# A change to a kernel

A Trainium2 kernel in Tile. Each change is traced through the code before it is run; then its result is given, and at the end why.

## The inputs

From the reference program:

~~~python
D_MODEL = 1024
BATCH = 1
SEQ = 256
DEPTH = 1
HEAD_DIM = 64
N_HEADS_FOX = 8
N_HEADS_MOBA = 8
FOX_WIDTH = N_HEADS_FOX * HEAD_DIM
MOBA_WIDTH = N_HEADS_MOBA * HEAD_DIM
MIX_WIDTH = FOX_WIDTH + MOBA_WIDTH
IN_WIDTH = 3 * FOX_WIDTH + 3 * MOBA_WIDTH + N_HEADS_FOX
Q_BLOCK = 128
MOBA_BLOCK = 256
MOBA_TOPK = 3
MOBA_Q_CHUNK = 64
NUM_BUCKETS = 32
MAX_DISTANCE = 128
N_EXPERTS = 32
TOP_K = 4
D_EXPERT = D_MODEL
SWIGLU_LIMIT = 7.0
SWIGLU_ALPHA = 1.702
EXPERT_ROW_BLOCK = 128
RMS_EPS = 1e-6
D_FF = 2816
F_GROUPS = 4
F_GROUP_CH = 128
F_WIDTH = F_GROUPS * F_GROUP_CH
DA_HEADS = 4
DA_HEAD_DIM = 64
DA_V_DIM = 2 * DA_HEAD_DIM
QK_WIDTH = DA_HEADS * 2 * DA_HEAD_DIM
V_WIDTH = DA_HEADS * DA_V_DIM
GATE_WIDTH = 2 * D_MODEL
IN_WIDTH_2 = F_WIDTH + 2 * QK_WIDTH + V_WIDTH + GATE_WIDTH
REL_BUCKETS = 32
REL_MAX_DIST = 128
NORM_EPS = 1e-6
SUBLN_EPS = 1e-5
_drawn_inputs = setup_inputs
def setup_inputs(seed=0):
    out = dict(first_inputs(seed))
    for name, value in second_inputs(seed + 1).items():
        if name != "x":
            out[name + "_2"] = value
    return out
def setup_inputs(seed=0):
    import zlib
    import numpy as np
    out = dict(_drawn_inputs(seed))
    spreads = {}
    factors = {'g_post_ffn': 3.39,
     'b_router': 2.841,
     'b_gate_up': 8.0,
     'b_down': 8.0,
     'ffn1_norm_2': 6.884,
     'mix_norm_2': 4.402,
     'lambda_q2_2': 37.52,
     'lambda_k2_2': 200.0,
     'subln_g_2': 179.325,
     'ffn2_norm_2': 29.562,
     'final_norm_2': 22.516,
     'rel_bias_2': 7.101,
     'lambda_k1_2': 4.118}
    for name, (base, spread) in spreads.items():
        noise = np.random.default_rng([zlib.crc32(name.encode()), seed]).standard_normal(out[name].shape)
        drawn = base * np.exp(spread * noise) if base else spread * noise
        out[name] = jnp.asarray(drawn.astype(out[name].dtype))
    for name, factor in factors.items():
        out[name] = (out[name] * factor).astype(out[name].dtype)
    return out
~~~

## The kernel

This version passes the check below. Parts that the changes do not touch are left out, as marked.

~~~python
import numpy as np
from contextlib import ExitStack
import concourse.bass as bass
import concourse.tile as tile
from concourse import mybir
import concourse._compat as _compat
def _quiet(msg, *args, **kwargs):
    pass
_compat.warn_once_per_call_stack = _quiet
_compat.log.warn_once_per_call_stack = _quiet
try:
    bass.log.warn_once_per_call_stack = _quiet
# ... lines 13 to 20 left out
OP = mybir.AluOpType
ET = mybir.EngineType
PSUM = bass.MemoryType.PSUM
AX = mybir.AxisListType
T, D, KD = 256, 1024, 8
NE, SL = 32, 64
# ... lines 27 to 39 left out
def _consts():
    p = np.arange(128)
    ident = np.eye(128)
    ones = np.ones((128, 128))
# ... lines 44 to 50 left out
    c1 = np.concatenate([ident, ones, iota, sel3, sel4], axis=1).astype(np.float32)
# ... lines 52 to 57 left out
    for g, (a, b) in enumerate(((0, 5), (2, 3), (1, 5), (2, 4))):
        r = slice(8 * g, 8 * g + 8)
# ... lines 60 to 78 left out
def build(tc, A, out, dbg=None):
# ... lines 80 to 85 left out
    def open_ring(n):
        cm = tc.tile_pool(name=f"ring{len(rings)}", bufs=1, reuse_waits="tile")
        rings.append({"pool": cm.__enter__(), "cm": cm, "slots": [None] * n})
# ... lines 89 to 101 left out
    ident, ones, iota, sel3 = c1[:, 0:128], c1[:, 128:256], c1[:, 256:384], c1[:, 384:416]
# ... lines 103 to 107 left out
    def add(key, src, cols=4096, parts=128):
        plan.append((key, src, cols, parts))
# ... lines 110 to 118 left out
    for e in range(NE):
# ... lines 120 to 131 left out
    plan_ffn("ffn1")
    for j in (1, 2, 3, 0):
        add(("win2", j), A["win2"][j])
    for j in (4, 5, 6, 7):
        add(("win2", j), A["win2"][j])
    add(("wf",), A["wf"])
    add(("wa",), A["wa"])
    for j in range(2):
        add(("wout2", j), A["wout2"][j])
    plan_ffn("ffn2")
    index = {it[0]: i for i, it in enumerate(plan)}
    tiles = {}
    state = {"issued": 0, "done": {}}
    first2 = index["ffn1", "gu", 0]
    last_e = index["gu", NE - 1, 0]
    second_e = index["dn", 1, 0]
    def fill():
        while state["issued"] < len(plan):
            i = state["issued"]
            key, src, cols, parts = plan[i]
            if src is None:
                state["small"]()
                state["issued"] += 1
                continue
            free = [(state["done"].get(c, 0) if c is not None else -1, r, n)
                    for r, rg in enumerate(rings[:1 if i >= first2 else 2 if i >= last_e else 4 if i >= second_e else 5])
                    for n, c in enumerate(rg["slots"]) if c is None or c in state["done"]]
            if not free:
                return
            _, r, n = min(free)
            rings[r]["slots"][n] = i
            t = rings[r]["pool"].tile([128, 4096], F32, name=f"ring{n}")
# ... lines 164 to 170 stand in the diff
    def chunk(key):
        return tiles[index[key]]
    def release(key):
        i = index[key]
        tiles.pop(i)
        state["done"][i] = len(state["done"])
        fill()
    def split(pool, src, shape, tag, bufs, pattern=None):
        hi = pool.tile(shape, F32R, name=tag + "h", bufs=bufs)
        lo = pool.tile(shape, F32R, name=tag + "l", bufs=bufs)
        nc.scalar.activation(hi, src, AF.Copy)
        nc.vector.tensor_tensor(lo, src, hi.bitcast(F32), op=OP.subtract)
        return hi, lo
    class Stream:
        def __init__(self, pool, pieces, bufs):
            self.pool, self.pieces, self.bufs = pool, pieces, bufs
            self.made, self.used, self.t = 0, 0, {}
        def _make(self, n):
            while self.made < min(n, len(self.pieces)):
                key, view, last = self.pieces[self.made]
                if key and index[key] not in tiles:
                    return
                src = view(chunk(key) if key else None)
                hi = self.pool.tile([128, 512], F32R, name="wh", bufs=self.bufs)
                lo = self.pool.tile([128, 512], F32R, name="wl", bufs=self.bufs)
                dh = hi
                dl = lo
                if len(src.shape) == 3:
                    dh = hi[:, :].rearrange("p (k n) -> p k n", k=src.shape[1])
                    dl = lo[:, :].rearrange("p (k n) -> p k n", k=src.shape[1])
                nc.scalar.activation(dh, src, AF.Copy)
                nc.vector.tensor_tensor(dl, src, dh.bitcast(F32), op=OP.subtract)
                if last:
# ... lines 204 to 210 left out
        def ahead(self, n=None):
            self._make(self.used + (self.bufs - 1 if n is None else n))
    def cols(key, kk=KD, tiles_=4):
        out_ = []
        for j in range(tiles_):
            for h in range(kk // 4):
                out_.append((key, lambda c, j=j, h=h: c.rearrange("p (k n) -> p k n", k=kk)[
                    :, 4 * h:4 * h + 4, 128 * j:128 * j + 128], j == tiles_ - 1 and h == kk // 4 - 1))
# ... lines 219 to 238 left out
    LNEXP = "natural_log_exp_and_others"
    nc.scalar.preload_act_table_set(LNEXP)
# ... lines 241 to 243 left out
    ps = fs.enter_context(tc.tile_pool(name="psa", bufs=2, space=PSUM))
    fp = ExitStack()
    pw = fp.enter_context(tc.tile_pool(name="pw", bufs=1, side="right"))
# ... lines 247 to 255 left out
    wr = keep.tile([128, KD, NE], F32, name="wr")
# ... lines 257 to 285 left out
    for c in range(2):
        p = ps.tile([128, 512], F32, name="mm")
        for i in range(4):
            nc.tensor.matmul(p[:, 128 * i:128 * i + 128], lhsT=sg[:, 4 * c + i:4 * c + i + 1].to_broadcast([128, 128]),
                             rhs=ident, start=True, stop=True, skip_group_check=True)
# ... lines 291 to 300 left out
    def ada_rows(j, r, tag="sc"):
# ... lines 302 to 308 left out
        if r == 0:
            ada_row[0] = pa.tile([128, 256], F32, name="row", bufs=1)
            nc.scalar.activation(ada_row[0], p, AF.Copy)
        else:
            nc.vector.tensor_add(ada_row[0], ada_row[0], p)
    def ada_sum(n, dst, b, row=None, tag="sc", bufs=2):
# ... lines 315 to 319 left out
        nc.vector.tensor_add(dst, pm[:, :, 0:n], b)
    def sumsq_tile(pool, pst, src, k, n=KD, eng="act"):
        sq = pool.tile([128, T], F32, name="sq", bufs=3)
        nc.scalar.activation(sq, src, AF.Square)
        nc.tensor.matmul(pst, lhsT=ones, rhs=sq, start=(k == 0), stop=(k == n - 1), skip_group_check=True)
    pss = ps.tile([128, T], F32, name="sc", bufs=2)
    for k in range(KD):
        sumsq_tile(pa, pss, xT[:, k], k)
    ada_rows(0, 0)
    def newton():
        ada_cols(0, 0, 8)
        return pa.tile([128, T], F32, name="sq", bufs=3)
    rs = rstd_of(pa, pss, D, 1e-6, newton)
# ... lines 333 to 341 left out
    ws = Stream(pw, pieces, 4)
    first = [ps.tile([128, 2, T], F32, name="vv", bufs=2) for _ in range(2)]
    first += [ps.tile([128, 2, T], F32, name="mm") for _ in range(2)]
    def first_products(n, k):
        wh, wl = ws.get()
        for j in range(4):
            s = slice(128 * j, 128 * j + 128)
# ... lines 349 to 364 left out
    def high(k):
        ht[k] = pa.tile([128, T], F32, name="sq", bufs=3)
        nc.scalar.activation(ht[k], xr[:, k], AF.Identity, bias=mod[:, k:k + 1], scale=gm[:, k:k + 1])
        nc.scalar.activation(hh[:, k], ht[k], AF.Copy)
    def low(k):
        (nc.gpsimd if k else nc.vector).tensor_tensor(hl[:, k], ht.pop(k), hh[:, k].bitcast(F32), op=OP.subtract)
    def ahead(n):
        ws.ahead(min(n, 16 - ws.used))
    P = first_products
    seq = [(normed, 0), (normed, 1), (shift, 0), (scale, 0), (high, 0), (low, 0), (ahead, 1), (scale, 1), (high, 1),
           (low, 1), (ahead, 2)]
    seq += [(normed, k) for k in range(2, 6)] + [(ahead, 4), (P, 0, 0), (normed, 6), (normed, 7)]
    for q in range(4):
# ... lines 378 to 384 left out
        seq += [(P, 0, k + 1), (P, 1, k), (P, 1, k + 1), (ahead, 4)]
# ... lines 386 to 415 left out
    def proj_tile(st, p, bh, bl, kk=KD):
        for h in range(kk // 4):
            wh, wl = st.get()
            for i in range(4):
                k = 4 * h + i
                s = slice(128 * i, 128 * i + 128)
                mm3(p, wh[:, s], wl[:, s], bh[:, k], bl[:, k], k == 0, k == kk - 1)
            st.ahead()
    def proj_tok(st, p, bh, bl, between=None):
        for k in range(KD):
# ... lines 426 to 428 left out
            for tt in range(2):
                s = slice(128 * tt, 128 * tt + 128)
                mm3(p[tt], bh[:, k, s], bl[:, k, s], wh, wl, k == 0, k == KD - 1)
            st.ahead()
        return p
    bg = keep.tile([128, 3072], BF, name="bg")
    def expert_bias(i):
        b = chunk(("bexp",)) if i < 8 else None
        s, r = zip(*((slice(384 * j, 384 * j + 384), rest[:, 384 * (j % 4):384 * (j % 4) + 384])
                     for j in (i, i - 1, i - 3)))
        if i < 8:
            nc.scalar.activation(bg[0:96, s[0]], b[0:96, s[0]], AF.Copy)
            nc.gpsimd.tensor_tensor(r[0][0:64], b[0:64, s[0]], bg[0:64, s[0]], op=OP.subtract)
        if 1 <= i < 9:
            nc.scalar.activation(bg[0:64, s[1]], r[1][0:64], AF.Copy)
# ... lines 444 to 448 left out
    def q_tile(n, j):
        p = ps.tile([128, T], F32, name="mm")
        proj_tile(ws, p, hh, hl)
        nc.scalar.activation(qT[n][:, j], p, AF.Copy, scale=0.125)
    def k_tile(n, j):
        p = ps.tile([128, T], F32, name="mm")
        proj_tile(ws, p, hh, hl)
        nc.vector.tensor_copy(kT[n][:, j], p)
    proj_out("a")
    for j in range(2):
        nc.vector.tensor_copy(kT["a"][:, 2 * j:2 * j + 2], first[2 + j])
        nc.scalar.activation(qT["a"][:, 2 * j:2 * j + 2], first[j], AF.Copy, scale=0.125)
    for j in range(4):
        nc.gpsimd.tensor_copy(wf[:, :, 8 * j:8 * j + 8], wf8)
    ws.ahead()
    pf = ps.tile([128, T], F32, name="mm")
    proj_tile(ws, pf, hh, hl)
    z = pf8.tile([32, T], F32, name="z")
    az = pa.tile([32, T], F32, name="sq", bufs=3)
# ... lines 468 to 476 left out
    def cum_of(hd):
        cum[hd] = pf8.tile([32, T], F32R, name="cumS", bufs=2)
        nc.scalar.activation(cum[hd], cum["A"], AF.Copy, scale=sel32[0:32, hd:hd + 1])
    def forget_a():
        p = ps.tile([128, 2, 32], F32, name="sc", bufs=2)
        for tt in range(2):
            nc.tensor.transpose(p[:, tt], z[:, 128 * tt:128 * tt + 128], ident[0:32, 0:32])
        nc.vector.tensor_copy(lfT, p)
    def forget_b():
        pc = ps.tile([32, T], F32, name="sc", bufs=2)
        for tt in range(2):
            nc.tensor.matmul(pc, lhsT=lfT[:, tt], rhs=tri[:, T * tt:T * tt + T], start=(tt == 0), stop=(tt == 1))
        hi = pa.tile([32, T], F32R, name="sq", bufs=3)
        lo = pa.tile([32, T], F32, name="sq", bufs=3)
        t = pa.tile([32, T], F32, name="sq", bufs=3)
        cum["A"] = pf8.tile([32, T], F32, name="z")
        nc.scalar.activation(hi, pc, AF.Copy)
# ... lines 494 to 506 left out
    for tt, p in enumerate(proj_tok(ws, [ps.tile([128, 512], F32, name="mm") for _ in range(2)], hh, hl, between)):
# ... lines 508 to 511 left out
    def scores(h):
# ... lines 513 to 521 left out
        for i, nk in enumerate((128, 256)):
            qs = slice(128 * i, 128 * i + 128)
# ... lines 524 to 528 left out
    def soft(h):
# ... lines 530 to 535 left out
        for i, (c0, c1_, b0) in enumerate(((0, 128, 128), (128, 384, 0))):
# ... lines 537 to 543 left out
    def trans(h):
        s, _ = PT[h]
        pt = ps.tile([128, 384], F32, name="pt", bufs=1)
        for i in range(3):
            nc.tensor.transpose(pt[:, 128 * i:128 * i + 128], s[:, 128 * i:128 * i + 128], ident)
        st_[h] = pa.tile([128, 384], F32, name="st", bufs=2)
        if h % 2 or h > 7:
            nc.scalar.activation(st_[h], pt, AF.Copy)
        else:
            nc.vector.tensor_copy(st_[h], pt)
    def pv(h):
# ... lines 555 to 561 left out
        o = slice(64 * (h % 2), 64 * (h % 2) + 64)
# ... lines 563 to 570 left out
    def mixT(j, tag="sc", bufs=2):
        _, mx = pmix.pop(j)
        pt = ps.tile([128, T], F32, name=tag, bufs=bufs)
        for i in range(2):
            nc.tensor.transpose(pt[:, 128 * i:128 * i + 128], mx[:, i], ident)
        nc.scalar.activation(mh[:, j], pt, AF.Copy)
        nc.vector.tensor_tensor(ml[:, j], pt, mh[:, j].bitcast(F32), op=OP.subtract)
    proj_out("b")
    for h in range(8):
# ... lines 580 to 596 left out
        if h < 2:
            for k in range(4 * h, 4 * h + 4):
                if k == 4 * h + 2:
                    soft(h)
                wh, wl = ws.get()
                for tt in range(2):
                    t_ = slice(128 * tt, 128 * tt + 128)
                    mm3(pvb[tt], hh[:, k, t_], hl[:, k, t_], wh, wl, k == 0, k == 7)
                ws.ahead()
        elif h < 4:
            q_tile("b", 2 * h - 3)
        elif h < 7:
# ... lines 609 to 629 left out
    def out_products(n):
        for _ in range(n):
            k, c, tt = units.pop(0)
            if tt == 0:
                piece[c] = ws.get()
            wh, wl = piece[c]
            s = slice(128 * tt, 128 * tt + 128)
            mm3(wacc[c, tt], mh[:, k, s], ml[:, k, s], wh, wl, k == 0, k == KD - 1)
            if tt == 1:
                ws.ahead()
# ... lines 640 to 642 left out
    def modulation():
# ... lines 644 to 648 left out
        gain_["w"] = pa.tile([128, KD, NE], F32, name="wrg")
# ... lines 650 to 652 left out
    def along(dst, col, tag="sc", bufs=2, cs=(0, 1)):
        for c in cs:
            p = ps.tile([128, 512], F32, name=tag, bufs=bufs)
            for i in range(4):
                nc.tensor.matmul(p[:, 128 * i:128 * i + 128], lhsT=col[:, 4 * c + i:4 * c + i + 1].to_broadcast(
                    [128, 128]), rhs=ident, start=True, stop=True, skip_group_check=True)
            if dst[0] is None or c and dst[1] is None:
                dst[c] = p
            elif len(dst) == 2:
                nc.scalar.activation(dst[c], p, AF.Copy)
            else:
                for i in range(2):
                    nc.scalar.activation(dst[2 * c + i], p[:, 256 * i:256 * i + 256], AF.Copy)
# ... lines 666 to 673 left out
    def logits_sum(dst, row):
        nc.tensor.matmul(dst, lhsT=row, rhs=sel3, start=True, stop=True, skip_group_check=True)
    for h in range(8, 17):
# ... lines 677 to 699 left out
        if h == 13:
            gtmb = pa.tile([128, D], F32, name="csb")
        if h in (13, 14):
            along([gtmb[:, 0:512], gtmb[:, 512:1024]], gtm, cs=(h - 13,))
        if h == 14:
            lgc = pa.tile([128, NE], F32, name="lgc")
            p = ps.tile([128, NE], F32, name="sc", bufs=2)
# ... lines 707 to 710 left out
        if h == 15:
            xt = pa.tile([128, 2, D], F32, name="qkb")
            nc.scalar.dma_start(xt, A["x"])
            lgk = keep.tile([128, KD, NE], F32, name="wr")
            xw = lgk[:, 4:6]
            p = logits_rows(slice(0, T), "sc", 2)
            r = pa.tile([128, T], F32, name="sq", bufs=3)
            nc.vector.tensor_copy(r, p)
        if h == 16:
            p = ps.tile([128, 2, NE], F32, name="sc", bufs=2)
# ... lines 721 to 744 left out
    def squares(tt, c, src):
        junk = pa.tile([128, 512], BF, name="row", bufs=1)
        nc.scalar.activation(junk, src, AF.Square, scale=1.0 / 32.0, accum_out=ssq[:, tt, c:c + 1])
    def rstd1(dst, tt):
        r, v, n = (t[:, tt:tt + 1] for t in (dst, rv, rn))
# ... lines 750 to 752 left out
    def newton(dst, tt):
        r, v, n = (t[:, tt:tt + 1] for t in (dst, rv, rn))
# ... lines 755 to 757 left out
    h2t = keep.tile([128, 2, D], F32, name="bias8")
    lg, mk = lgk[:, 0:2], lgk[:, 2:4]
    def half(c):
        return slice(512 * c, 512 * c + 512)
# ... lines 762 to 765 left out
    def turned(tt, src):
        for c in range(2):
            p = flip[tt, c] = ps.tile([128, 4, 128], F32, name=("mm", "vv")[tt], bufs=2)
            for i in range(4):
                k = 4 * c + i
                nc.tensor.transpose(p[:, i], src[:, tt, 128 * k:128 * k + 128], ident)
    def taken(tt, eng):
        for c in range(2):
            d, p = xT[:, 4 * c:4 * c + 4, 128 * tt:128 * tt + 128], flip.pop((tt, c))
            if eng[c] == "a":
                nc.scalar.activation(d, p, AF.Copy)
# ... lines 777 to 782 left out
    def gain_h2(tt):
        for i in range(4):
            s = slice(256 * i, 256 * i + 256)
            nc.gpsimd.tensor_mul(h2t[:, tt, s], xt[:, tt, s], gfb[i])
    gfb = [pa.tile([128, 256], F32, name="mix", bufs=4) for _ in range(4)]
    pl = ps.tile([128, 2, NE], F32, name="mix", bufs=1)
    posm = keep.tile([128, 2, NE], F32, name="posm")
    gate = keep.tile([128, 2, NE], F32, name="gate")
    cnt = keep.tile([1, NE + 1], I32, name="cnt")
# ... lines 792 to 795 left out
    lrow = pa.tile([128, T], F32, name="sq", bufs=3)
    def logits_of(tt):
        t = slice(128 * tt, 128 * tt + 128)
# ... lines 799 to 841 left out
    rows = [pa.tile([128, 256], F32, name="sq", bufs=3) for _ in range(2)]
    for i in range(2):
        nc.scalar.activation(rows[i], pa_[:, 256 * i:256 * i + 256], AF.Copy)
    for tt in range(2):
        nc.vector.scalar_tensor_tensor(lg[:, tt], lg[:, tt], rs2[:, tt:tt + 1], lgc, op0=OP.mult, op1=OP.add)
    m8 = pa.tile([128, 2, 8], F32, name="m8")
    lr = pa.tile([128, 2, NE], F32, name="lr")
    nm2 = keep.tile([128, 2], F32, name="nm2")
    gs = keep.tile([128, 2], F32, name="gs")
    for tt in range(2):
# ... lines 852 to 856 left out
    pp = ps.tile([128, 2, NE], F32, name="mm", bufs=2)
    nc.tensor.matmul(pp[:, 0], lhsT=strict, rhs=mk[:, 0], start=True, stop=True, skip_group_check=True)
    nc.tensor.matmul(pp[:, 1], lhsT=ones, rhs=mk[:, 0], start=True, stop=False, skip_group_check=True)
    nc.tensor.matmul(pp[:, 1], lhsT=strict, rhs=mk[:, 1], start=False, stop=True, skip_group_check=True)
    pcnt = ps.tile([1, NE], F32, name="mm", bufs=2)
    for tt in range(2):
        nc.tensor.matmul(pcnt, lhsT=ones[:, 0:1], rhs=mk[:, tt], start=(tt == 0), stop=(tt == 1))
# ... lines 864 to 868 left out
    for tt in range(2):
        nc.vector.tensor_scalar(S0[:, tt], iota[:, 0:SL], posm[:, tt, 0:1], None, op0=OP.is_equal)
    h2_rows(1)
    dump("h2t", h2t)
    nc.vector.tensor_copy(cnt[:, 0:NE], pcnt)
    nc.vector.tensor_reduce(cnt[:, NE:NE + 1], pcnt, axis=AX.X, op=OP.max)
    turned(1, xt)
    taken(1, "aa")
    dump("x1", xT)
    pm = ps.tile([128, 4, 2], F32, name="mix", bufs=1)
    for i in range(4):
        nc.tensor.matmul(pm[:, i], lhsT=rows[i // 2][:, 128 * (i % 2):128 * (i % 2) + 128], rhs=sel4[:, 0:2], start=True,
                         stop=True, skip_group_check=True)
    p = ps.tile([128, 4, 128], F32, name="pt", bufs=1)
    for tt in range(2):
        for k in range(KD):
            nc.tensor.matmul(p[:, k % 4, 64 * (k // 4):64 * (k // 4) + 64], lhsT=h2t[:, tt, 128 * k:128 * k + 128],
                             rhs=S0[:, tt], start=(tt + k == 0), stop=(tt == 1), skip_group_check=True)
    nc.vector.tensor_add(m_, pm, b_)
    nc.vector.tensor_mul(gtf, mod[:, 40:48], V("g_post_ffn"))
    dump("posm", posm)
    fa.close()
    keep2 = ctx.enter_context(tc.tile_pool(name="keep2", bufs=1, side="right", reuse_waits="tile"))
    fm = ExitStack()
    pe = fm.enter_context(tc.tile_pool(name="pe", bufs=1, side="right", reuse_waits="tile"))
    xe = pe.tile([128, 4, 128], F32, name="xe", bufs=2)
    nc.scalar.activation(xe, p, AF.Copy)
    fs.close()
    ps = fm.enter_context(tc.tile_pool(name="pse", bufs=1, space=PSUM, reuse_waits="tile"))
    big = ExitStack()
    pacc = big.enter_context(tc.tile_pool(name="pacc", bufs=1, space=PSUM, side="right", reuse_waits="tile"))
    acc2 = [pacc.tile([128, 2, T], F32, name=f"acc{i}") for i in range(4)]
    acc = [acc2[k // 2][:, k % 2] for k in range(KD)]
    sel = pe.tile([128, NE], BF, name="sel")
    nc.vector.tensor_copy(sel, sel3)
    def slots(e, r, pair=None, S=None):
        z, nb = ("z", 1) if r else ("", 2)
        po = posm[:, :, e]
        if r:
# ... lines 908 to 916 stand in the diff
            nc.vector.tensor_scalar(pair[:, tt, c], iota[:, c], po[:, tt:tt + 1], gate[:, tt, e:e + 1],
                                    op0=OP.is_equal, op1=OP.mult)
        return S, pair
    def gather(S):
        p = ps.tile([128, 512], F32, name="rot", bufs=2)
        for tt in range(2):
            for h in range(2):
                nc.tensor.matmul(p[64 * h:64 * h + 64], lhsT=S[:, tt], rhs=h2t[:, tt, 512 * h:512 * h + 512],
                                 start=(tt == 0), stop=(tt == 1), skip_group_check=True)
        x = pe.tile([128, 512], F32, name="glu", bufs=1)
        nc.scalar.activation(x, p, AF.Copy)
# ... lines 928 to 939 stand in the diff
        nc.sync.dma_start(w, src)
        return w
    def gate_up(e, xe, r=0, hook=None):
        pg = ps.tile([128, 512], F32, name="h", bufs=2)
        pl_ = ps.tile([128, 512], F32, name="h", bufs=2)
# ... lines 945 to 958 stand in the diff
                        wk = w[:, kk, 1024 * i:1024 * i + 1024]
                    x = xe[:, k % 4, 64 * (k // 4):64 * (k // 4) + 64]
                    for hf in range(2):
                        nc.tensor.matmul(p[64 * hf:64 * hf + 64], lhsT=x, rhs=wk[:, 512 * hf:512 * hf + 512],
                                         start=False, stop=(k == KD - 1), skip_group_check=True)
            if hook:
                hook(j)
        g = pe.tile([128, 512], F32, name="glu", bufs=1)
# ... lines 967 to 976 stand in the diff
        for j in range(4):
# ... lines 978 to 984 stand in the diff
        lse = sel[0:96, e:e + 1].to_broadcast([96, SL])
        for oh_ in range(2):
            c = 2048 + 512 * oh_
            nc.tensor.matmul(py[64 * oh_:64 * oh_ + 64], lhsT=lse, rhs=bg[0:96, c:c + 512], start=True, stop=False,
                             skip_group_check=True)
        for c in range(2):
            w = None if r else chunk(("dn", e, c)).rearrange("p (k f) -> p k f", k=4)
            for j in range(4):
                if r:
                    wk = again(A["w_down"][e, 512 * c + 128 * j:512 * c + 128 * j + 128, :])
                else:
                    wk = w[:, j]
                for oh_ in range(2):
                    nc.tensor.matmul(py[64 * oh_:64 * oh_ + 64], lhsT=at[:, j, 64 * c:64 * c + 64],
                                     rhs=wk[:, 512 * oh_:512 * oh_ + 512], start=False, stop=(c == 1 and j == 3),
                                     skip_group_check=True)
        if r:
# ... lines 1002 to 1017 stand in the diff
            for oh_ in range(2):
                nc.tensor.matmul(acc[4 * oh_ + dd], lhsT=y[64 * oh_:64 * oh_ + 64, 128 * dd:128 * dd + 128],
                                 rhs=s[64 * oh_:64 * oh_ + 64, :], start=False, stop=False, skip_group_check=True)
    def slots_q(e, n, shape, tag, g=None):
        po = pe.tile([128, 2], F32, name="poz", bufs=1)
        nc.vector.tensor_scalar(po, posm[:, :, e], -64.0, None, op0=OP.add)
        S = pe.tile(shape, F32, name=tag, bufs=1)
        for tt in range(2):
            nc.vector.tensor_scalar(S[:, tt, 0:32 * n].rearrange("p (g s) -> p g s", g=n),
                                    iota[:, None, 0:32].to_broadcast([128, n, 32]), po[:, tt:tt + 1],
                                    None if g is None else gate[:, tt, e:e + 1], op0=OP.is_equal,
                                    **({} if g is None else {"op1": OP.mult}))
        return S
    def gather_q(e, xe, p):
        S = slots_q(e, 1, [128, 2, SL], "Sz")
        for tt in range(2):
            for g in range(4):
                nc.tensor.matmul(p[32 * g:32 * g + 32, 0], lhsT=S[:, tt, 0:32], rhs=h2t[:, tt, T * g:T * g + T],
                                 start=(tt == 0), stop=(tt == 1), skip_group_check=True)
        x = pe.tile([128, T], F32, name="SgTz", bufs=1)
        nc.scalar.activation(x, p[:, 0], AF.Copy)
        for c in range(2):
            nc.tensor.transpose(p[:, 1, 128 * c:128 * c + 128], x[:, 128 * c:128 * c + 128], ident)
        nc.scalar.activation(xe, p[:, 1], AF.Copy)
    def gate_up_q(e, xe, p, ks):
        lse = sel[0:96, e:e + 1].to_broadcast([96, 32])
        for k in ks:
            w = chunk(("gu", e, max(k, 0) // 2)).rearrange("p (k f) -> p k f", k=2)
            for g in range(4):
                c = slice(512 * g, 512 * g + 512)
                if k < 0:
                    nc.tensor.matmul(p[32 * g:32 * g + 32], lhsT=lse, rhs=bg[0:96, c], start=True, stop=False,
                                     skip_group_check=True)
                else:
                    x = 128 * (k % 2) + 32 * (k // 2)
                    nc.tensor.matmul(p[32 * g:32 * g + 32], lhsT=xe[:, x:x + 32], rhs=w[:, k % 2, c], start=False,
                                     stop=(k == KD - 1), skip_group_check=True)
    def act_q(p, l):
        g = pe.tile([128, 512], F32, name="glu", bufs=1)[0:64]
        nc.vector.tensor_scalar(g, p[0:64], 7.0, None, op0=OP.min)
        s = pe.tile([128, 512], F32, name="sig", bufs=1)[0:64]
# ... lines 1059 to 1062 left out
    def down_q(e, l):
        p = ps.tile([128, 4, 64], F32, name="rot", bufs=2)
        for j in range(4):
            nc.tensor.transpose(p[:, j], l[:, 128 * j:128 * j + 128], ident[0:64, 0:64])
        at = pe.tile([128, 4, 64], F32, name="aTq")
        nc.scalar.activation(at, p, AF.Copy)
        st = sgT(slots_q(e, 4, [128, 2, 128], "Sgz", 1), 1)
# ... lines 1070 to 1074 left out
        for j in range(4):
            for o in range(2):
                for c in range(2):
                    w = chunk(("dn", e, c)).rearrange("p (k f) -> p k f", k=4)
                    g = 64 * o + 32 * c
                    nc.tensor.matmul(p[g:g + 32], lhsT=at[:, j, 32 * c:32 * c + 32],
# ... lines 1081 to 1083 left out
        nc.scalar.activation(y, p, AF.Copy)
# ... lines 1085 to 1087 left out
    def buckets():
# ... lines 1089 to 1093 left out
        def hl(t, shape, nm):
            parts = []
            for i, (op, by) in enumerate(((OP.arith_shift_right, 12), (OP.bitwise_and, 4095))):
                ti = pl8.tile([128, 512], I32, name="aTz")[:, 0:shape[1]]
                nc.vector.tensor_scalar(ti, t, by, None, op0=op)
                if nm == "pk":
                    tf = pe.tile([128, 512], F32, name=("sig", "lin")[i], bufs=1)[:, 0:T]
                else:
                    tf = pl8.tile(shape, F32, name=nm + str(i))
                nc.vector.tensor_copy(tf, ti)
                parts.append(tf)
# ... lines 1105 to 1108 left out
        rel = pe.tile([128, 2, T], F32, name="glu", bufs=1)
# ... lines 1110 to 1134 left out
    def ffn_pieces(n):
        gu_, dn_ = [], []
        for t in range(NFF):
            gu_.append([((n, "gu", t // 2), lambda c, t=t, i=i, h=h: c.rearrange("p (k n) -> p k n", k=KD)[
                :, 4 * h:4 * h + 4, 256 * i + 128 * (t % 2):256 * i + 128 * (t % 2) + 128],
                t % 2 == 1 and i == 1 and h == 1) for i in range(2) for h in range(2)])
            dn_.append([((n, "dn", t // 4), lambda c, t=t, h=h: c[:, 1024 * (t % 4) + 512 * h:
# ... lines 1142 to 1156 left out
        for tt in range(2):
# ... lines 1158 to 1161 left out
        for tt in range(2):
# ... lines 1163 to 1165 left out
    S, Sg = slots(0, 0, None, S0)
    for i in range(4):
        nc.vector.memset(acc2[i], 0.0)
    pend = None
    fw = ExitStack()
    for e in range(NE):
# ... lines 1172 to 1175 left out
        if e == NE - 1:
            close_ring()
            close_ring()
            pws = fw.enter_context(tc.tile_pool(name="pws", bufs=1, reuse_waits="tile"))
            ws = Stream(pws, pieces, 8)
        nxt = slots(e + 1, 0, Sg) if e + 1 < NE else None
        v = nc.values_load(cnt[0:1, e:e + 1], engines=[ET.PE, ET.Activation, ET.DVE], min_val=0, max_val=T,
                           skip_runtime_bounds_check_because="a count of at most 256 tokens")
        xq = pe.tile([128, T], F32, name="xq")
        lq = pe.tile([64, 512], F32, name="lq")
        ahead = {}
        def further(ks):
            with tc.If(v > SL):
                if ks[0] < 0:
                    gather_q(e, xq, ahead["gq"])
                gate_up_q(e, xq, ahead["pq"], ks)
                if ks[-1] == KD - 1:
                    act_q(ahead["pq"], lq)
        def hook(j):
            if j == 1 and nxt and e > 2:
                ahead["x"] = gather(nxt[0])
            if j == 2 and nxt and e > 2:
                ahead["xe"] = gatherT(ahead["x"])
            if j == (2 if e > 2 else 0):
                ahead["gq"] = ps.tile([128, 2, T], F32, name="rot", bufs=2)
                ahead["pq"] = ps.tile([128, 512], F32, name="rot", bufs=2)
            if e > 2 and j == 2:
                further(range(-1, 6))
                for c in range(3):
                    release(("gu", e, c))
            if e < 3 and j < 3:
                further(range(-1 if j == 0 else 2 * j, 2 * j + 2))
                release(("gu", e, j))
        a = gate_up(e, xe, 0, hook)
        further(range(6, 8))
        release(("gu", e, 3))
        if e < 3:
# ... lines 1213 to 1226 stand in the diff
            release(("dn", e, j))
        if nxt:
            Sg = nxt[1]
        for _ in range(2):
            if steps and e >= 2:
                steps.pop(0)()
    full = [ET.PE, ET.Activation, ET.DVE, ET.SP]
    why = "a count of at most 256 tokens"
    v = nc.values_load(cnt[0:1, NE:NE + 1], engines=full, min_val=0, max_val=T, skip_runtime_bounds_check_because=why)
    with tc.If(v > 32 + SL):
        for e in range(NE):
            v = nc.values_load(cnt[0:1, e:e + 1], engines=full, min_val=0, max_val=T,
                               skip_runtime_bounds_check_because=why)
            with ExitStack() as st:
                for r in range(1, 4):
                    st.enter_context(tc.If(v > 32 + SL * r))
# ... lines 1243 to 1263 stand in the diff
    nc.scalar.activation(rs_y, v, AF.Ln)
    nc.scalar.activation(rs_y, rs_y, AF.Exp, scale=-0.5)
    dump("bias2", bias2)
    fm.close()
    fb = ExitStack()
    pb2 = fb.enter_context(tc.tile_pool(name="pb2", bufs=1, side="right", reuse_waits="tile"))
    pg = fb.enter_context(tc.tile_pool(name="pg", bufs=1, space=PSUM, reuse_waits="tile"))
    def begin(xh, xl, g, make_x, add):
        sums = None
        p = [pg.tile([128, 2, T], F32, name="gu", bufs=3) for _ in range(2)]
        pss = pg.tile([128, T], F32, name="ss", bufs=1)
        w = []
        def products(k):
            if k % 4 == 0:
                w[:] = [ws.get() for _ in range(4)]
            s = slice(128 * (k % 4), 128 * (k % 4) + 128)
            for t in range(4):
                mm3(p[t // 2][:, t % 2], w[t][0][:, s], w[t][1][:, s], xh[:, k], xl[:, k], k == 0 and t % 2 == 0,
                    k == KD - 1)
# ... lines 1283 to 1288 stand in the diff
                    nc.scalar.activation(sq, xT[:, k - 1:k + 1], AF.Square)
            if k > 1:
                nc.vector.scalar_tensor_tensor(xl[:, k - 2], xT[:, k - 2], V(g, k - 2), xh[:, k - 2].bitcast(F32),
                                               op0=OP.mult, op1=OP.subtract)
            if k < KD and k % 2 and add:
                if k > 1:
                    nc.vector.tensor_add(sq, sq, sums)
                sums = sq
# ... lines 1297 to 1306 stand in the diff
            for k in range(KD):
                products(k)
                if k in (3, 5):
                    ws.ahead(4)
            for i in range(2):
                nc.tensor.matmul(pss, lhsT=ones, rhs=sums[:, i], start=(i == 0), stop=(i == 1), skip_group_check=True)
        nc.scalar.preload_act_table_set(LNEXP)
        r = rstd_of(pb2, pss, D, 1e-6)
        ws.ahead()
        return p, r
    pf_now = None
    def half_down(pd, k):
        nc.vector.scalar_tensor_tensor(xT[:, k], pd[k], 0.5, xT[:, k], op0=OP.mult, op1=OP.add)
    def ffn(n, g, make_x, add):
        nonlocal pf_now
        fx = ExitStack()
        pf_now = pf_ = fx.enter_context(tc.tile_pool(name="pf" + n, bufs=1, side="right", reuse_waits="tile"))
        xhl = rings[1]["pool"].tile([128, 4096], F32R, name="ring0")
        xh, xl = (xhl[:, i:i + 2048].rearrange("p (k t) -> p k t", k=KD) for i in (0, 2048))
        first, r = begin(xh, xl, g, make_x, add)
        big.close()
        pd = big.enter_context(tc.tile_pool(name="pd" + n, bufs=1, space=PSUM, side="right",
                                            reuse_waits="tile"))
        pd = [pd.tile([128, 2, T], F32, name=f"pd{i}") for i in range(4)]
        pd = [pd[j // 2][:, j % 2] for j in range(KD)]
        act = {}
        def gu(t):
            p = pg.tile([128, 2, T], F32, name="gu", bufs=3)
            for i in range(2):
                proj_tile(ws, p[:, i], xh, xl)
            evac(t, p)
        def evac(t, p):
# ... lines 1339 to 1344 left out
        def dn(ts):
            for h in range(2):
                w = [ws.get() for _ in ts]
                if len(ts) > 1 and h == 1:
                    ws.ahead(6)
                for i in range(4):
                    j = 4 * h + i
                    c = slice(128 * i, 128 * i + 128)
                    for t, (wh, wl) in zip(ts, w):
                        mm3(pd[j], wh[:, c], wl[:, c], *act[t], t == 0 and j % 2 == 0, t == NFF - 1)
                if len(ts) == 1:
                    ws.ahead()
# ... lines 1357 to 1364 left out
    def mixer(make_x):
# ... lines 1366 to 1387 left out
        held = [rings[1]["pool"].tile([128, 4096], F32, name=f"ring{i}") for i in range(2)]
        q2, k2 = (held[0][:, i:i + 1024].rearrange("p (j t) -> p j t", j=4) for i in (0, 1024))
        v2, u2 = (held[0][:, i:i + 1024].rearrange("p (j t) -> p j t", j=2) for i in (2048, 3072))
        sig = held[1][:, :].rearrange("p (k i t) -> p k i t", k=KD, i=2)
        def pt(evac):
            p = pg.tile([128, 2, T], F32, name="gu", bufs=3)[:, 0]
            proj_tile(ws, p, xh, xl)
            evac(p)
        def ptok(dst):
            p = [pg.tile([128, 512], F32, name="gu", bufs=3) for _ in range(2)]
            for tt, p in enumerate(proj_tok(ws, p, xh, xl)):
                nc.scalar.activation(dst[:, tt], p, AF.Copy, scale=rt[:, tt:tt + 1])
# ... lines 1400 to 1402 left out
        def sc2(h, qt):
# ... lines 1404 to 1410 left out
            for m in range(2):
# ... lines 1412 to 1415 left out
                pr.append(s)
# ... lines 1417 to 1424 left out
        def pa(h):
            p = ps_.tile([128, 2, T], F32, name="at", bufs=1)
            for qt in range(2):
                a = att.pop((h, qt))
                for kt in range(2):
                    nc.tensor.transpose(p[:, kt, 128 * qt:128 * qt + 128], a[:, 128 * kt:128 * kt + 128], ident)
            at_[h] = pmx.tile([128, 2, T], F32, name="atT", bufs=2)
            nc.scalar.activation(at_[h], p, AF.Copy)
        def pb(h):
            at = at_.pop(h)
            po = ps_.tile([128, T], F32, name="ot", bufs=1)
            for kt in range(2):
                nc.tensor.matmul(po, lhsT=v2[:, kt, 128 * h:128 * h + 128], rhs=at[:, kt], start=(kt == 0),
                                 stop=(kt == 1), skip_group_check=True)
            sq = pb2.tile([128, 2, T], F32, name="sq", bufs=2)[:, 0]
            nc.scalar.activation(sq, po, AF.Square)
            o = pmx.tile([128, T], F32, name="o", bufs=2)
            nc.vector.tensor_scalar(o, po, sub, None, op0=OP.mult)
            o_[h] = (o, sq)
        def pc(h):
            o, sq = o_.pop(h)
            po = pg.tile([128, T], F32, name="ss", bufs=1)
            nc.tensor.matmul(po, lhsT=ones, rhs=sq, start=True, stop=True, skip_group_check=True)
            ro = rstd_of(pmx, po, 128, 1e-5)
            nc.vector.tensor_mul(o, o, ro)
            nc.scalar.activation(oh[:, h], o, AF.Copy)
# ... lines 1451 to 1453 left out
        def fa(g):
            c = dft
            p = ps_.tile([128, 2, T], F32, name="at", bufs=1)
# ... lines 1457 to 1462 left out
            nc.scalar.activation(at_[g], p, AF.Copy)
        def fb(g):
# ... lines 1465 to 1469 left out
            nc.scalar.activation(yh[:, g], po, AF.Copy)
# ... lines 1471 to 1473 left out
        def gate(j):
            side, nt = j // 8, j % 8
            pt(lambda p: nc.vector.tensor_mul(sig[:, nt, side], p, r))
        def sigmoid(j):
            nc.scalar.activation(sig[:, j % 8, j // 8], sig[:, j % 8, j // 8], AF.Sigmoid)
# ... lines 1479 to 1484 left out
        prt = ps_.tile([128, 2, T], F32, name="at", bufs=1)
        for tt in range(2):
            nc.tensor.transpose(prt[:, tt, 0:128], r[:, 128 * tt:128 * tt + 128], ident)
# ... lines 1488 to 1509 left out
        def split_merged(nt):
            m = ms[nt]
            nc.scalar.activation(gh[:, nt], m[:, 0], AF.Copy)
            nc.gpsimd.tensor_tensor(gl[:, nt], m[:, 0], gh[:, nt].bitcast(F32), op=OP.subtract)
        for nt in range(KD):
            p = pg.tile([128, 2, T], F32, name="gu", bufs=3)
            proj_tile(ws, p[:, 0], yh, yl, 4)
            proj_tile(ws, p[:, 1], oh, ol, 4)
            m = pmx.tile([128, 2, T], F32, name="atT", bufs=2)
            nc.vector.tensor_tensor(m, p, sig[:, nt], op=OP.mult)
            (nc.vector if nt == KD - 1 else nc.gpsimd).tensor_add(m[:, 0], m[:, 0], m[:, 1])
            ms.append(m)
# ... lines 1522 to 1527 left out
    def post_moe(k):
# ... lines 1529 to 1531 left out
        nc.vector.scalar_tensor_tensor(t, acc[k], gtf[:, k:k + 1], rs_y, op0=OP.mult, op1=OP.mult)
# ... lines 1533 to 1536 left out
    def out_proj(k):
        if k == 0:
            pp = [pg.tile([128, 2, T], F32, name="gu", bufs=3) for _ in range(2)]
            for t in range(4):
                po[t] = pp[t // 2][:, t % 2]
                wh, wl = ws.get()
                for i in range(4):
                    s = slice(128 * i, 128 * i + 128)
                    mm3(po[t], wh[:, s], wl[:, s], gh[:, i], gl[:, i], i == 0 and t % 2 == 0, False)
                ws.ahead()
        if k < 4:
            wh, wl = ws.get()
            for i in range(4):
                s = slice(128 * i, 128 * i + 128)
                mm3(po[k], wh[:, s], wl[:, s], gh[:, 4 + i], gl[:, 4 + i], False, i == 3)
            ws.ahead()
        else:
            po[k] = pg.tile([128, 2, T], F32, name="gu", bufs=3)[:, 0]
            proj_tile(ws, po[k], gh, gl)
        nc.vector.tensor_add(xT[:, k], po[k], xT[:, k])
    pd = ffn("ffn2", "ffn2_norm_2", out_proj, True)
    nc.scalar.preload_act_table_set(LNEXP)
    sums = None
    xg = pb2.tile([128, KD, T], F32, name="big_h")
    for k in range(KD):
        half_down(pd, k)
        if k % 2:
            sq = pb2.tile([128, 2, T], F32, name="sq", bufs=2)
            nc.scalar.activation(sq, xT[:, k - 1:k + 1], AF.Square)
            if k > 1:
                nc.vector.tensor_add(sq, sq, sums)
            sums = sq
    pss = pg.tile([128, T], F32, name="ss", bufs=1)
    for i in range(2):
        nc.tensor.matmul(pss, lhsT=ones, rhs=sums[:, i], start=(i == 0), stop=(i == 1), skip_group_check=True)
    for k in range(KD):
        nc.scalar.activation(xg[:, k], xT[:, k], AF.Copy, scale=V("final_norm_2", k))
    rs = rstd_of(pb2, pss, D, 1e-6, lambda: pb2.tile([128, 2, T], F32, name="sq", bufs=2)[:, 0])
# ... lines 1575 to 1583 left out
def _colchunks(w, n=512):
    K, N = w.shape
# ... lines 1586 to 1591 left out
def _layout(inp):
    f = {k: np.asarray(v) for k, v in inp.items()}
    a = {}
    a["x"] = np.ascontiguousarray(f["x"][0].reshape(2, 128, D).transpose(1, 0, 2))
# ... lines 1596 to 1607 left out
    w = f["w_ada"][0].reshape(D, 48, 128)
# ... lines 1609 to 1618 left out
    a["wout"] = np.ascontiguousarray(f["w_out"][0].reshape(2, 4, 128, D).transpose(0, 2, 1, 3)).reshape(2, 128, 4096)
    a["rel_bias"] = np.ascontiguousarray(f["rel_bias"])
    a["w_router"] = np.ascontiguousarray(f["w_router"][0].reshape(KD, 128, NE).transpose(1, 0, 2))
# ... lines 1622 to 1626 left out
    for n in ("ffn1", "ffn2"):
        g = f[n + "_wg_2"][0].reshape(D, 11, 1, 256)
        u = f[n + "_wu_2"][0].reshape(D, 11, 1, 256)
        a[n + "_gu"] = _colchunks(np.concatenate([g, u], axis=2).reshape(D, 2 * FF))
# ... lines 1631 to 1636 left out
def kernel(**inputs):
# ... lines 1638 to 1641 left out
    args = {n[3:]: nc.dram_tensor(n, v.shape, mybir.dt.from_np(v.dtype), kind="ExternalInput").ap()
# ... lines 1643 to 1648 left out
    return np.ascontiguousarray(got.reshape(D, T).T).reshape(1, T, D)
~~~

## The check

Each version is built for the chip and then run in the instruction-level simulator with its race detector on. The run must end, and the outputs must be finite and agree with the reference within bounds. A version can fail by a data race, a semaphore race, a deadlock, NaN or inf, wrong values, a read of memory that it has not written, or a refusal by the build. The simulator fills memory that was never written with NaN and refuses most reads of bytes that still belong to an earlier tile. Tile gives a tile its slot at its first write; tiles of one tag take their slots in the order in which the code first writes them, while other ready work may be reordered; a deadlock over slots is found when the kernel is built.

## Change 1, to the kernel above

~~~diff
--- before.py
+++ after.py
@@ -164,7 +164,11 @@
             dst = t[0:parts, 0:cols]
             if len(src.shape) == 3:
                 dst = dst.rearrange("p (k f) -> p k f", k=src.shape[1])
-            if i >= 6:
+            if i in (last_e + 3, last_e + 5):
+                n = src.shape[1] // 2
+                nc.sync.dma_start(dst[:, 0:n], src[:, 0:n])
+                nc.sync.dma_start(dst[:, n:], src[:, n:])
+            elif i >= 6:
                 nc.sync.dma_start(dst, src)
             tiles[i] = t
             state["issued"] += 1
@@ -908,9 +912,10 @@
             po = pe.tile([128, 2], F32, name="poz")
             nc.vector.tensor_scalar(po, posm[:, :, e], float(-(32 + SL * r)), None, op0=OP.add)
         made, S = S, pe.tile([128, 2, SL], F32, name="S" + z, bufs=nb) if S is None else S
-        if r or e % 2 == 0:
+        alone = r or e == NE - 1
+        if alone or e % 2 == 0:
             pair = pe.tile([128, 2, 128], F32, name="Sg" + z, bufs=nb)
-        c = slice(0, 128) if r else slice(SL * (e % 2), SL * (e % 2) + SL)
+        c = slice(0, 128) if alone else slice(SL * (e % 2), SL * (e % 2) + SL)
         for tt in range(2):
             if made is None:
                 nc.vector.tensor_scalar(S[:, tt], iota[:, 0:SL], po[:, tt:tt + 1], None, op0=OP.is_equal)
@@ -928,12 +933,12 @@
         return x
     def gatherT(x, r=0):
         return actT(x, pl8.tile([128, 4, 128], F32, name="xez") if r else pe.tile([128, 4, 128], F32, name="xe", bufs=2))
-    def sgT(Sg, r=0):
+    def sgT(Sg, r=0, n=128):
         p = ps.tile([128, T], F32, name="rot", bufs=2)
         for tt in range(2):
-            nc.tensor.transpose(p[:, 128 * tt:128 * tt + 128], Sg[:, tt], ident)
+            nc.tensor.transpose(p[0:n, 128 * tt:128 * tt + 128], Sg[:, tt, 0:n], ident)
         s = pe.tile([128, T], F32, name="SgT" + ("z" if r else ""), bufs=1)
-        nc.scalar.activation(s, p, AF.Copy)
+        nc.scalar.activation(s[0:n], p[0:n], AF.Copy)
         return s
     def again(src):
         w = pl8.tile([128, D], F32, name="wz", bufs=1)
@@ -945,14 +950,15 @@
         lse = sel[0:96, e:e + 1].to_broadcast([96, SL])
         for j in range(4):
             w = None if r else chunk(("gu", e, j)).rearrange("p (k f) -> p k f", k=2)
-            for i, p in enumerate((pg, pl_)):
-                if j == 0:
+            if j == 0:
+                for i, p in enumerate((pg, pl_)):
                     for hf in range(2):
                         c = 1024 * i + 512 * hf
                         nc.tensor.matmul(p[64 * hf:64 * hf + 64], lhsT=lse, rhs=bg[0:96, c:c + 512], start=True,
                                          stop=False, skip_group_check=True)
-                for kk in range(2):
-                    k = 2 * j + kk
+            for kk in range(2):
+                k = 2 * j + kk
+                for i, p in enumerate((pg, pl_)):
                     if r:
                         wk = again(A["w_gate_up"][e, 128 * k:128 * k + 128, 1024 * i:1024 * i + 1024])
                     else:
@@ -967,10 +973,11 @@
         nc.vector.tensor_scalar(g, pg, 7.0, None, op0=OP.min)
         s = pe.tile([128, 512], F32, name="sig", bufs=1)
         nc.scalar.activation(s, g, AF.Sigmoid, scale=1.702)
+        nc.vector.tensor_mul(s, g, s)
         l = pe.tile([128, 512], F32, name="yz" if r else "lin", bufs=1)
-        nc.vector.tensor_scalar(l, pl_, 7.0, -7.0, op0=OP.min, op1=OP.max)
-        nc.vector.scalar_tensor_tensor(l, l, 1.0, g, op0=OP.add, op1=OP.mult)
-        nc.vector.tensor_mul(l, l, s)
+        for c in (slice(0, 256), slice(256, 512)):
+            nc.vector.tensor_scalar(l[:, c], pl_[:, c], 7.0, -7.0, op0=OP.min, op1=OP.max)
+            nc.vector.scalar_tensor_tensor(l[:, c], l[:, c], 1.0, s[:, c], op0=OP.add, op1=OP.mult)
         return l
     def actT(a, t=None):
         p = ps.tile([128, 4, 128], F32, name="rot", bufs=2)
@@ -978,7 +985,8 @@
             nc.tensor.transpose(p[:, j], a[:, 128 * j:128 * j + 128], ident)
         if t is None:
             t = pe.tile([128, 4, 128], F32, name="aT", bufs=1)
-        nc.scalar.activation(t, p, AF.Copy)
+        for j in (0, 2):
+            nc.scalar.activation(t[:, j:j + 2], p[:, j:j + 2], AF.Copy)
         return t
     def down(e, at, r=0):
         py = ps.tile([128, 512], F32, name="h", bufs=2)
@@ -1002,16 +1010,21 @@
             y = pe.tile([128, 512], F32, name="yz", bufs=1)
             nc.scalar.activation(y, py, AF.Copy)
             return y
+        if e == NE - 1:
+            y = pe.tile([128, D], F32, name="y", bufs=1)
+            nc.scalar.activation(y[:, 0:256], py[:, 0:256], AF.Copy)
+            nc.vector.tensor_copy(y[:, 256:512], py[:, 256:512])
+            return y
         if e % 2 == 0:
             pair["y"] = pe.tile([128, D], F32, name="y", bufs=1)
         o = 64 * (e % 2)
         nc.scalar.activation(pair["y"][o:o + 64, 0:512], py[0:64], AF.Copy)
         nc.vector.tensor_copy(pair["y"][o:o + 64, 512:1024], py[64:128])
     pair = {}
-    def combine2(s):
+    def combine2(s, n=128):
         y = pair["y"]
         for k in range(KD):
-            nc.tensor.matmul(acc[k], lhsT=y[:, 128 * k:128 * k + 128], rhs=s, start=False, stop=False,
+            nc.tensor.matmul(acc[k], lhsT=y[0:n, 128 * k:128 * k + 128], rhs=s[0:n], start=False, stop=False,
                              skip_group_check=True)
     def combine(y, s):
         for dd in range(4):
@@ -1213,14 +1226,18 @@
             ahead["x"] = gather(nxt[0])
         xe = ahead.get("xe")
         if pend is not None:
-            combine2(pend)
+            combine2(pend, 64 if e == NE - 1 else 128)
             pend = None
         if e % 2:
             pend = sgT(Sg)
+        elif e == NE - 2:
+            pend = sgT(Sg, 0, 64)
+        if e == NE - 1:
+            nc.scalar.preload_act_table_set(LNEXP)
         at = actT(a)
         if e < 3:
             xe = gatherT(ahead["x"])
-        down(e, at)
+        last = down(e, at)
         with tc.If(v > SL):
             combine(*down_q(e, lq))
         for j in range(2):
@@ -1243,21 +1260,23 @@
                     S, Sz = slots(e, r)
                     az = actT(gate_up(e, gatherT(gather(S), r), r), pl8.tile([128, 512], F32, name="aTz")[:, :].rearrange("p (a b) -> p a b", a=4))
                     combine(down(e, az, r), sgT(Sz, r))
-    nc.scalar.preload_act_table_set(LNEXP)
     pss = ps.tile([128, T], F32, name="rot", bufs=2)
     sums = []
-    for k in range(KD):
-        nc.tensor.matmul(acc[k], lhsT=pair["y"][:, 128 * k:128 * k + 128], rhs=pend, start=False, stop=True,
-                         skip_group_check=True)
-        if k % 2:
-            sq = pe.tile([128, 2, T], F32, name="xe", bufs=2)
-            nc.scalar.activation(sq, acc2[k // 2], AF.Square)
-            if k > 1:
-                nc.vector.tensor_add(sq, sq, sums)
-            sums = sq
-    for i in range(2):
-        nc.tensor.matmul(pss, lhsT=ones, rhs=sums[:, i], start=(i == 0), stop=(i == 1), skip_group_check=True)
-    ws.ahead()
+    for dd in range(4):
+        for h in range(2):
+            nc.tensor.matmul(acc[4 * h + dd], lhsT=last[64 * h:64 * h + 64, 128 * dd:128 * dd + 128],
+                             rhs=pend[64 * h:64 * h + 64, :], start=False, stop=True, skip_group_check=True)
+        if dd % 2:
+            for i in (dd // 2, 2 + dd // 2):
+                sq = pe.tile([128, 512], F32, name=("sig", "xe", "glu", "xe")[i], bufs=1 + i % 2)[:, :].rearrange(
+                    "p (i t) -> p i t", i=2)
+                nc.scalar.activation(sq, acc2[i], AF.Square)
+                sums.append(sq)
+    for n, sq in enumerate(sums):
+        for i in range(2):
+            nc.tensor.matmul(pss, lhsT=ones, rhs=sq[:, i], start=(n + i == 0), stop=(n + i == 4),
+                             skip_group_check=True)
+    ws.ahead(3)
     rs_y = keep.tile([128, KD, T], F32, name="bias8")[:, 0]
     v = pe.tile([128, 512], F32, name="lin", bufs=1)[:, 0:T]
     nc.vector.tensor_scalar(v, pss, 1.0 / D, 1e-6, op0=OP.mult, op1=OP.add)
@@ -1283,6 +1302,8 @@
         for k in range(KD + 2):
             if k < KD:
                 make_x(k)
+                if not add and k in (1, 3, 5):
+                    ws.ahead(4 + k // 2)
                 nc.scalar.activation(xh[:, k], xT[:, k], AF.Copy, scale=V(g, k))
                 if k % 2:
                     sq = pb2.tile([128, 2, T], F32, name="sq", bufs=2)
@@ -1297,10 +1318,12 @@
             if not add:
                 if k > 1:
                     products(k - 2)
-                if k % 2 and k < KD:
+                if k % 2 and k > 1:
                     for i in range(2):
-                        nc.tensor.matmul(pss, lhsT=ones, rhs=sq[:, i], start=(k + i == 1), stop=(k + i == KD),
+                        nc.tensor.matmul(pss, lhsT=ones, rhs=sums[:, i], start=(k + i == 3), stop=(k + i == KD + 2),
                                          skip_group_check=True)
+                if k % 2:
+                    sums = sq
                 if k in (5, 7):
                     ws.ahead(4)
         if add:
~~~

### Trace

Step 1. Hunks in order.
- `fill`: items `last_e + 3` and `last_e + 5` load by two DMAs into halves of one ring tile.
- `slots`: expert 31 gets its own "Sg" tile, all 128 columns.
- `sgT`: optional row count `n` over tag "SgT" and a "rot" bank.
- `gate_up`: both starts come first, then `kk` outside `i`; the multiply by `s` moves and "lin" is made in halves.
- `actT`: two half evacuations.
- `down`: expert 31 writes `y[:, 0:512]` by ACT and DVE and returns it.
- `combine2`: row count `n`.
- Main loop: `n` is 64 for expert 30's part, and the table preload moves earlier.
- Tail: products by row halves; squares in "sig", "xe", "glu", "xe"; `ws.ahead(3)`.
- `begin`: extra `ws.ahead(4 + k // 2)`, and the `pss` sums run one odd trip later.

Step 2. Do the split loads cover the tile? `chunk(("gu", e, j))` is viewed with k=2 and `("dn", e, c)` with k=4, so n is 1 or 2, and `[:, 0:n]` plus `[:, n:]` cover the range disjointly. The plan lines are left out; were the source two-dimensional, the halves would still cover it. Each DMA is its own tracked write, so a reader of its bytes waits for it. Closed.

Step 3. Does expert 31's selector hold the right slots in rows 64..127? The old odd case wrote `iota[:, c]` with c = 64..127 against the same `po` that `S` compares with `iota[:, 0:SL]`. For odd experts to gather and combine the same tokens, iota must repeat 0..63 in its second half. The r path relies on this too: `combine` uses both halves of `s` for the same slots. Hence `Sg` for expert 31 repeats the 64 slots twice, which is what `last[64 * h:64 * h + 64, ...]` with `pend[64 * h:64 * h + 64, :]` needs, because `py` stacks output halves by 64 rows. The finding is that the layout agrees.

Step 4. "Sg" rotation, bufs=2. Tiles: pair 28/29, pair 30, pair 31. `slots(31)` runs in trip 30 and takes the slot of pair 28/29, whose last reader is `sgT(Sg)` in trip 29. In trip 30, `Sg` is still pair 30; `Sg = nxt[1]` comes at the trip's end. Pair 30 has only columns 0..63 written, and `sgT(Sg, 0, 64)` reads `Sg[:, tt, 0:n]` only. It writes `p[0:64]` and copies `s[0:64]`; `combine2(pend, 64)` reads `y[0:64]` and `s[0:64]`. Expert 30 writes y rows 0..63, columns 0..1023. No unwritten byte is read.

Step 5. Order over "y" and "SgT", one buffer each. Trip 30: `combine2(pend, 128)` reads y 28/29, then `sgT`, then `down(30)` makes the next y. Trip 31: `combine2(pend, 64)`, then `sgT` full, then `down(31)` makes y and returns it. Every old tile has its last read before the new write in code. `last` and `pend` stay live through the overflow block, where r copies use "yz" and "SgTz", and `down` with r returns before the `NE - 1` branch. Closed.

Step 6. Could `down(31)` collide on PSUM, with ACT reading `py[:, 0:256]` and DVE `py[:, 256:512]`? The Trainium skill's PSUM page makes read against read in one bank and quadrant a collision. Tile's bank tracker orders two engines on one bank of one tensor, so the copies run one after the other. The half copies in `actT` against transposes 2 and 3 close the same way.

Step 7. `gate_up`: starts clear bits per quadrant pair (0..63, 64..127) of each of two banks, before any accumulation. For r, each `again` tile is used by two matmuls before the next. Arithmetic: s becomes g·sig, l becomes (clip+1)·s, the same product. In-place `tensor_mul(s, g, s)` is an exact overlap, with both inputs at partition 0.

Step 8. Row tiles. The tail writes acc[0] (bank 0, rows 0..63), acc[4] (bank 2, rows 64..127), acc[1], acc[5], then banks 1 and 3. Each bank sees one row tile. `combine2` with 64 rows touched banks 2 and 3 from row tile 0, but the transposes of `sgT` and `actT` come after it, the TensorE page has matmuls complete in program order, and TensorE reads `at` and `pend` only after waiting for ACT's copies of those transposes, so by then it has waited for work behind `combine2`. No conflict.

Step 9. Tail squares. dd=1: acc2[0] and acc2[2] are complete, into "sig" and "glu". dd=3: acc2[1] and acc2[3], into "xe" twice with bufs=2. Expert 31's own `xe` was last read in `gate_up`; nothing is gathered into "xe" after it. `n + i == 0` is only (0,0), `== 4` only (3,1). All four squares are summed. Preload: the r path's Sigmoid may follow it; the ScalarE page says a load is placed before every activation that needs one.

Step 10. `begin` sums: k=3 uses sq of k=1 (start 3+0), k=5 and 7 use the previous pair, k=9 uses sq of k=7 and stops at 9+1=10. Live "sq" tiles are two at most, matching bufs=2. Four pairs summed. Closed.

Step 11. Stream depth, bufs=8. After `ws.ahead(3)` three pieces exist; k=1 gives 4. At k=2 `products(0)` gets 4, so used is 4. At k=3 `ws.ahead(5)` asks for 9 pieces, and at k=5 `ws.ahead(6)` for 10. Piece 8 needs piece 0's slot, yet pieces 0..3 are still read by `products(1)` to `products(3)`, which come later in code. Is that a cycle? The write of piece 8 waits for those matmuls. They need `xh` and `xl` for k=1..3, made by `post_moe`, ACT and DVE from other tags; none needs piece 8. Pieces 4..7 have their own slots. Ready work may be ordered ahead of the held write, so the scheduler delays piece 8 until `products(3)`. The body of `get` is left out; at worst fewer pieces are made. No printed edge closes a cycle, though this over-ask is the least comfortable place.

Step 12. Weighing. No certain fault was found. The riskiest new access is the early first write of pieces 8 and 9 over slots whose readers come later in code; the absence of any dependence of `products(1..3)` on them closes it. Second is expert 31's repeated selector, closed by the odd columns `iota[:, c]`. The forecast is a pass, with a slot deadlock as the main alternative.

Verdict before the run: it passes the check (chance of passing: 80 in 100).

### Result

The version deadlocked.

~~~text
DeadlockException: Deadlock detected!
Tile wh_25850 (needed by I-25852, InstActivation from kernel.py::205) is waiting for a slot of tag 'wh' (without tag= or offset=, a tile's tag is its name) of pool 'pws' (bufs=8); all of that tag's slots are held by wh_25767, wh_25771, wh_25775, wh_25806, wh_25832, wh_25836, wh_25840, wh_25844.
Tile ring0_26079 (needed by I-26080, InstDMACopy from kernel.py::172) is waiting for a slot of tag 'ring0' (without tag= or offset=, a tile's tag is its name) of pool 'ring0' (bufs=1); all of that tag's slots are held by ring0_9896.
If the tiles on a line above must be live at the same time, raise bufs= for their tag or give some of them another tag.
  line 1668, in kernel: with tile.TileContext(nc) as tc:
~~~

## Trying a fix

Line 205 is the ACT copy into `hi` in `_make`; tag "wh" of `pws` has 8 buffers. `ws.ahead(3)` makes pieces 0..2 and `ws.ahead(4)` at k=1 makes piece 3. `products(0)` at k=2 raises `used` to 4, so the added `ws.ahead(4 + k // 2)` asks for 4+5=9 at k=3. The listed holders are pieces 0..7, and wh_25850 is piece 8. It wants piece 0's slot, which `products(1)` to `products(3)` still read later in code. The edge that closes the wait is not printed; likely ACT's later write of `xh[:, 3]`. The ring0_26079 load, from `fill` at line 172, is likely only held behind it. The count must be a total until `products(3)` is traced; subtracting `ws.used` gives 4, 5, 6 and also mends k=5, which asked for 10.

~~~diff
--- before.py
+++ after.py
@@ -1304,5 +1304,5 @@
                 make_x(k)
                 if not add and k in (1, 3, 5):
-                    ws.ahead(4 + k // 2)
+                    ws.ahead(4 + k // 2 - ws.used)
                 nc.scalar.activation(xh[:, k], xT[:, k], AF.Copy, scale=V(g, k))
                 if k % 2:
~~~

Totals become 4 at k=1, 5 at k=3 and 6 at k=5; the later `ws.ahead(4)` at k=5 brings 8, after `products(3)`. Pieces 8..11 come at k=7, when every reader of pieces 0..3 stands earlier in code. No tile or byte is added, and the gradual early making is kept. The risk is a second fault that the build error hid, in the moved table preload or the row-half tail products; neither shows one. Chance of passing: 83 in 100.

The patched version passed the check.

The run confirms that a request of 5 and 6 pieces in total at k=3 and k=5 ends the deadlock; it does not show which edge closed it, and the patched version was not run on a chip. The patch cures the fault for the check and keeps the gradual making. The try guessed at the edge through `xh[:, 3]` and at the cause of the ring0 line. Its "must be a total" is too strict: by its own count, 4 pieces asked for ahead of the 4 taken would also stay within the 8 buffers. Its totals rest on left-out lines: the body of `get`, and the calls that reach `begin` without `add`. They hold where `ws.used` is 0 on entry, which fits the nine tiles of the message. On a later entry with a larger `ws.used`, the patched calls would ask for little or nothing.

## Why change 1 failed

The deciding count, from the code and the message: at k=3 the pieces taken but still to be read, plus those asked for ahead, are 4 + 5 = 9 against the 8 buffers of `Stream(pws, pieces, 8)`, and the last readers of the taken ones stand later in the code.

Before the change, `begin` without `add` first called `ws.ahead(4)` at the end of k=5. It asks for 4 + 4 = 8 there and follows `products(3)`; the one at k=7 asks for 12, when pieces 0..3 have no reader left in later code.

The edge that closes the wait remains an inference. The copy of piece 8 and the later write of `xh[:, 3]` are both on ACT, and `products(3)` needs the second. The message names the ninth piece, and the patch ends the deadlock by mending k=3 and k=5 together; neither isolates that edge.

On a chip. The build stops while the instructions are being ordered, so no program exists and nothing reaches a chip.

The trace in hindsight. Step 11 reached the place and counted 9 and 10 pieces against 8 slots correctly, then closed it wrongly: "the scheduler delays piece 8 until `products(3)`". It took for granted that ready work would be ordered ahead of the held write. It looked at data and tags, and left out that `_make` writes `hi` on ACT ahead of `xh[:, 3]`, written on ACT in the same trip. That order is the likely edge behind its "No printed edge closes a cycle", though no message prints it.

Step 12 rested the pass on the same absence of dependence, though it did name the right place and a slot deadlock as the main alternative. The patched version passed with the rest of the change in place, so the run showed no second fault for the check.

To carry over. When a change prefetches further through a slot ring, count the pieces already taken but still to be read plus those asked for ahead, against `bufs`. Where the sum is larger, check whether the waiting first write stands in the code before work that the release needs, above all on its own engine, and do not count on reordering to save it.
